# A change to a kernel

A Trainium2 kernel in raw Bass. Each change is traced through the code before it is run; then its result is given, and at the end why.

## The inputs

From the reference program:

~~~python
D_MODEL = 2048
BATCH = 1
SEQ = 256
DEPTH = 1
DEC_BATCH = 8
DEC_SEQ = 16
PAST_LEN = 128
CHUNK = 64
HEAD_DIM = 128
A_HEADS = 8
A_LEFT_CHUNKS = 8
A_WINDOW = A_LEFT_CHUNKS * CHUNK
REL_CLIP = 128
B_HEADS = 8
FOX_QBLOCK = 128
A_WIDTH = A_HEADS * HEAD_DIM
B_WIDTH = B_HEADS * HEAD_DIM
PEER_HEADS = 8
PEER_NKEYS = 128
PEER_EXPERTS = PEER_NKEYS * PEER_NKEYS
PEER_TOPK = 16
PEER_QDIM = 256
PEER_HALF = PEER_QDIM // 2
PEER_TOK_BLOCK = 64
FORGET_BIAS_INIT = 3.0
EPS = 1e-6
IN_SPLITS = (A_WIDTH, A_WIDTH, A_WIDTH, B_WIDTH, B_WIDTH, B_WIDTH, B_HEADS, D_MODEL, D_MODEL)
IN_WIDTH = sum(IN_SPLITS)
ATT_SCALE = HEAD_DIM ** -0.5
kernel_name = "hybrid_stream_chunkband_fox_peer_step"
_drawn_inputs = setup_inputs
def setup_inputs(seed: int = 0) -> dict:
    key = jax.random.key(seed)
    ks = jax.random.split(key, 24)
    nrm = lambda k, shape, scale: jax.random.normal(k, shape, jnp.float32) * scale
    la = min(A_WINDOW, PAST_LEN)
    return {
        "x_prompt": nrm(ks[0], (BATCH, SEQ, D_MODEL), 1.0),
        "x_sample": nrm(ks[1], (DEC_BATCH, DEC_SEQ, D_MODEL), 1.0),
        "cache_a_k": nrm(ks[2], (DEPTH, DEC_BATCH, la, A_HEADS, HEAD_DIM), 1.0),
        "cache_a_v": nrm(ks[3], (DEPTH, DEC_BATCH, la, A_HEADS, HEAD_DIM), 1.0),
        "cache_b_k": nrm(ks[4], (DEPTH, DEC_BATCH, PAST_LEN, B_HEADS, HEAD_DIM), 1.0),
        "cache_b_v": nrm(ks[5], (DEPTH, DEC_BATCH, PAST_LEN, B_HEADS, HEAD_DIM), 1.0),
        "cache_b_lf": jax.nn.log_sigmoid(FORGET_BIAS_INIT + nrm(ks[6], (DEPTH, DEC_BATCH, PAST_LEN, B_HEADS), 1.0)),
        "ln1": 1.0 + nrm(ks[7], (DEPTH, D_MODEL), 0.02),
        "w_in": nrm(ks[8], (DEPTH, D_MODEL, IN_WIDTH), D_MODEL ** -0.5),
        "b_f": FORGET_BIAS_INIT + nrm(ks[9], (DEPTH, B_HEADS), 0.5),
        "qn_a": 1.0 + nrm(ks[10], (DEPTH, HEAD_DIM), 0.02),
        "kn_a": 1.0 + nrm(ks[11], (DEPTH, HEAD_DIM), 0.02),
        "qn_b": 1.0 + nrm(ks[12], (DEPTH, HEAD_DIM), 0.02),
        "kn_b": 1.0 + nrm(ks[13], (DEPTH, HEAD_DIM), 0.02),
        "rel_bias": nrm(ks[14], (DEPTH, A_HEADS, 2 * REL_CLIP + 1), 0.1),
        "w_br_a": nrm(ks[15], (DEPTH, A_WIDTH, D_MODEL), A_WIDTH ** -0.5),
        "w_br_b": nrm(ks[16], (DEPTH, B_WIDTH, D_MODEL), B_WIDTH ** -0.5),
        "w_out": nrm(ks[17], (DEPTH, D_MODEL, D_MODEL), D_MODEL ** -0.5),
        "ln2": 1.0 + nrm(ks[18], (DEPTH, D_MODEL), 0.02),
        "w_pq": nrm(ks[19], (DEPTH, D_MODEL, PEER_HEADS * PEER_QDIM), D_MODEL ** -0.5),
        "sub_keys": nrm(ks[20], (DEPTH, 2, PEER_NKEYS, PEER_HALF), PEER_HALF ** -0.5),
        "peer_u": nrm(ks[21], (DEPTH, PEER_EXPERTS, D_MODEL), D_MODEL ** -0.5),
        "peer_v": nrm(ks[22], (DEPTH, PEER_EXPERTS, D_MODEL), PEER_HEADS ** -0.5),
    }
def setup_inputs(seed=0):
    import zlib
    import numpy as np
    out = dict(_drawn_inputs(seed))
    spreads = {}
    factors = {'ln1': 2.809, 'qn_a': 6.964, 'qn_b': 5.464, 'kn_b': 2.753, 'rel_bias': 3.186, 'ln2': 4.038}
    for name, (base, spread) in spreads.items():
        noise = np.random.default_rng([zlib.crc32(name.encode()), seed]).standard_normal(out[name].shape)
        drawn = base * np.exp(spread * noise) if base else spread * noise
        out[name] = __import__('jax').numpy.asarray(drawn.astype(out[name].dtype))
    for name, factor in factors.items():
        out[name] = (out[name] * factor).astype(out[name].dtype)
    return out
~~~

## The kernel

This version passes the check below. Parts that the changes do not touch are left out, as marked.

~~~python
from contextlib import ExitStack
import concourse.bass as bass
# ... lines 3 to 8 stand in the diff
P = 128
D = 2048
KT = D // P
TT = 3
T = TT * P
CW = 512
HC = CW // P
NCH = D // CW
KP = 4
NP = KT // KP
HEADS = 8
GROUPS = HEADS // HC
WIDTH = HEADS * P
STREAMS = 8
SQ = P // STREAMS
CHUNK = 64
TOPK = 16
PH = 8
SLOTS = PH * TOPK
TURN = 4
TURNS = SLOTS // TURN
IDX = 4
DC = D // 2
QUAD = 4
QUADS = P // QUAD
UBUF = (8, 6)
STEPS = 9
FEW = TOPK // 2
RANK = 2 * P
# ... lines 38 to 43 stand in the diff
OUT_HALVES = (2, 2, 2, 2)
QUERY_HALVES = (2, 2, 0, 0)
HEAD_SLOTS = SLOTS // NCH
CONSTS = 15
EPS = 1e-6
ATT_SCALE = float(P) ** -0.5
MASKED = -1e30
FCOL = 6 * WIDTH
GCOL = FCOL + HEADS
CHUNKS = 6 * GROUPS + 5 * NCH
GATES, OUT, PQ = 6 * GROUPS, 6 * GROUPS + 3 * NCH, 6 * GROUPS + 4 * NCH
class Count:
    def __init__(self, sem, by=1):
        self.sem, self.value, self.by = sem, 0, by
    def inc(self, ins):
        ins.then_inc(self.sem, self.by)
        self.value += self.by
class Place:
    def __init__(self):
        self.halves = 0
    @property
    def turns(self):
        return self.halves // 2
    def first(self, tau):
        return tau == 0
    def next(self, halves):
        steps = [divmod(self.halves + k, 2) for k in range(halves)]
        self.halves += halves
        return steps
class Front:
    def __init__(self, sem, name, tiles, chunk0, streams):
        self.tiles, self.n, self.tokens, self.chunk0, self.streams = tiles, len(tiles), len(tiles) * P, chunk0, streams
        self.v_bank = 1 if streams else 0
        self.blocks = 2 if streams else 3
        self.segments = [(0, 2)] if streams else [(0, 1), (1, 2)]
        self.own = slice(tiles[0], tiles[-1] + 1)
        self.x_loaded = sem(f"x_loaded_{name}")
        self.xT_loaded = sem(f"xT_loaded_{name}")
        self.x_squared = sem(f"x_squared_{name}")
        self.rstd_ready = sem(f"rstd_ready_{name}")
        self.f_done = sem(f"f_done_{name}")
        self.z_each = sem(f"z_each_{name}")
        self.z_ready = sem(f"z_ready_{name}")
        self.z_steps = sem(f"z_steps_{name}")
        self.lf_ready = sem(f"lf_ready_{name}")
        self.xT_scaled = sem(f"xT_scaled_{name}")
        self.proj_read = sem(f"proj_read_{name}")
# ... lines 91 to 123 left out
    def after(self, c, s=NP - 1):
        return NP * (self.chunk0 + c) + s + 1 + NP
class Experts:
    def __init__(self, sem, name, first, turns, urow, vrow):
# ... lines 128 to 130 left out
        self.u_free = sem(f"u_free_{name}")
# ... lines 132 to 135 left out
class Prompt:
    def __init__(self, sem, urow, vrow, dense, ES):
        self.urow, self.vrow, self.dense = urow, vrow, dense
        own = [sem(f"u_loaded{n}_r") for n in range(6)]
        self.u_loaded = own[:2] + ES.u_loaded + ES.v_loaded + own[2:]
        self.u_base = [0] * 2 + [16 * SLOTS // 2] * 2 + [16 * SLOTS // 4] * 4 + [0] * 4
        self.v_loaded = [sem(f"v_loaded{n}_r") for n in range(len(vrow))]
        self.u_free = sem("u_free_r")
# ... lines 144 to 147 left out
        self.pair_placed = sem("pair_placed")
        self.act_turned = sem("act_turned")
        self.act_placed = sem("act_placed")
        self.grid_made = sem("grid_made")
        self.apart = sem("apart")
        self.j_hot = sem("j_hot")
        self.i_hot = sem("i_hot")
        self.a_hot = sem("a_hot")
# ... lines 156 to 160 left out
def build(nc, a):
    with ExitStack() as ctx:
# ... lines 163 to 166 left out
        bigs = sb("bigs", [P, 8 * D])
        bigr = sb("bigr", [P, 9 * D])
        hr = sb("hr", [P, 2 * D])
        yTr = sb("yTr", [P, 2 * D])
        spare = sb("spare", [P, 3 * DC])
        rows = bigs[:, 0:4 * D].rearrange("p (n d) -> p n d", n=4)
        xTs = bigs[:, 4 * D:5 * D].rearrange("p (k n) -> p k n", k=KT)
        yTs = bigs[:, 5 * D:6 * D]
        xn2s = bigs[:, 6 * D:7 * D]
        hs = bigs[:, 7 * D:8 * D]
        wring = bigr[:, 0:4 * D].rearrange("p (a b c) -> p a b c", a=NP, b=KP)
        xTr = bigr[:, 4 * D:6 * D].rearrange("p (k n) -> p k n", k=KT)
        work = bigr[:, 6 * D:9 * D]
        stage = sb("stage", [P, 2, CW])
# ... lines 181 to 205 left out
        eidx_s = sb("eidx_s", [P, SLOTS], U32)
        gates_s = sb("gates_s", [P, SLOTS])
        idxnow = sb("idxnow", [P, IDX, TURN], U32)
        pair = fold[:, 0:4 * P].rearrange("p (t n s) -> p t n s", t=2, n=2)
        pairT = [fold[:, n * P:(n + 2) * P].rearrange("p (n s) -> p n s", n=2) for n in (6, 18)]
        rdots, ractT, gates_r = (fold[:, n * P:(n + 2) * P].rearrange("p (t s) -> p t s", t=2) for n in (8, 12, 14))
        hidx, eidx_r = (fold[:, n * P:(n + 2) * P].bitcast(U32).rearrange("p (t s) -> p t s", t=2) for n in (10, 4))
        iotaP = fold[:, 16 * P:17 * P]
# ... lines 214 to 232 left out
        made = sem("made")
        biasS_loaded = sem("biasS_loaded")
        biasR_loaded = sem("biasR_loaded")
        masksS_ready = sem("masksS_ready")
        masksR_ready = sem("masksR_ready")
        ln2_loaded = sem("ln2_loaded")
        lf_stored = sem("lf_stored")
        ss_ready = sem("ss_ready")
        root_done = sem("root_done")
        cache_loaded = [sem("ck_loaded"), sem("cv_loaded")]
        best_ready = sem("best_ready")
        gate_exp = sem("gate_exp")
        picked = sem("picked")
        y_stored = sem("y_stored")
        dve_order = sem("dve_order")
        sp_turn = sem("sp_turn")
        pool_turn = sem("pool_turn")
        S = Front(sem, "s", (2,), 0, True)
        R = Front(sem, "r", (0, 1), CHUNKS, False)
        def lay(F, xT, att, y, h, mixed, xn2, prob):
            F.xT, F.h = xT, h
            F.yT = y.rearrange("p (s j n) -> p s j n", s=2, j=HEADS)
            w = HC * F.tokens
            F.qT, F.kT = (att[:, i * w:(i + 1) * w].rearrange("p (j n) -> p j n", j=HC) for i in range(2))
            F.v = att[:, 2 * w:3 * w].rearrange("p (t c) -> p t c", t=F.n)
            F.lfb = att[:, 3 * w:4 * w].rearrange("p (t j n) -> p t j n", t=F.n, j=HC)
            F.mT = mixed[:, 0:KT * F.tokens].rearrange("p (k n) -> p k n", k=KT)
            F.gate = mixed[:, KT * F.tokens:KT * F.tokens + 2 * F.n * CW].rearrange("p (s t c) -> p s t c", s=2, t=F.n)
            F.xn2 = xn2
            F.pkeys = y.rearrange("p (t b n) -> p t b n", t=F.n, b=2 * PH)
            F.pqT = normed[:, 0:F.n, :].rearrange("p t c -> p (t c)").rearrange("p (j n) -> p j n", j=HC)
            F.prob, F.probT = (prob[:, i * 6 * P:i * 6 * P + 2 * F.blocks * P].rearrange("p (w n) -> p w n", w=2)
                               for i in range(2))
        lay(S, xTs, hs[:, :], yTs[:, :], hs[:, :].rearrange("p (t d) -> p t d", t=1), work,
            xn2s[:, :].rearrange("p (t d) -> p t d", t=1), pwork)
        lay(R, xTr, hr[:, :], yTr[:, :], hr[:, :].rearrange("p (t d) -> p t d", t=2), work,
            work[:, 0:2 * D].rearrange("p (t d) -> p t d", t=2), pwork)
        ckT = work[:, 0:2 * D].rearrange("p (j b n) -> p j b n", j=HC, b=STREAMS)
        cv = yTr[:, :].rearrange("p (j b n) -> p j b n", j=HC, b=STREAMS)
        biasS = work[:, 2 * D:3 * D].rearrange("p (w h n) -> p w h n", w=2, h=HEADS)
        biasR = work[:, 0:D].rearrange("p (w h n) -> p w h n", w=2, h=HEADS)
        ln2b = spare[:, 0:D]
        S.junk, R.junk = rows[:, 0, :], work[:, 0:D]
        xTs_flat = xTs[:, :, :].rearrange("p k n -> p (k n)")
        xTr_flat = xTr[:, :, :].rearrange("p k n -> p (k n)")
        wflat = wring[:, :, :, :].rearrange("p a b c -> p a (b c)")
        ES = Experts(sem, "s", 2 * SLOTS, TURNS, [rows[:, n, :] for n in (0, 1)],
# ... lines 280 to 289 stand in the diff
            return n % UBUF[0] if t == 0 else (0, 1, 8, 9, 10, 11)[n % UBUF[1]]
        def landed(k):
            return ER.u_base[ring(k)] + 16 * sum(ring(m) == ring(k) for m in range(k + 1))
        def last_dot(u, end=2 * SLOTS):
            return max(m for m in range(end) if ring(m) == u)
        block = ctx.enter_context(nc.Block())
        @block.sync
        def _(sp):
            def chunk(n, pieces):
                for s, (w, k0, col) in enumerate(pieces):
                    sp.wait_ge(piece_done, NP * n + s + 1)
                    if not isinstance(n, int):
                        sp.sem_inc(sp_turn, 1)
                    src = w[k0 * P:(k0 + KP) * P, bass.ds(col, CW)].rearrange("(k p) c -> p k c", p=P)
                    sp.dma_start(wring[:, s, :, :], src).then_inc(w_loaded[s], 16)
            def full(w, col):
                return [(w, KP * s, col) for s in range(NP)]
            sp.dma_start(ln1s[:, :], a["ln1"]).then_inc(S.xT_loaded, 16)
            sp.dma_start(xTs[:, :, :], a["xTs"].rearrange("p (k n) -> p k n", k=KT)).then_inc(S.xT_loaded, 16)
            for F in (S, R):
                c0 = F.chunk0
                for G in range(2 * GROUPS):
                    br, g = G // GROUPS, G % GROUPS
                    for c in range(3):
                        chunk(c0 + 3 * G + c, full(a["w_in"], (3 * br + c) * WIDTH + g * CW))
                        if F is S and G == 0 and c == 0:
                            sp.dma_start(S.h, a["x"][2 * P:T, :].rearrange("(t p) d -> p t d", p=P)
                                         ).then_inc(S.x_loaded, 16)
                with sp.Fori(0, NCH) as i:
                    n = i * 3 + (c0 + GATES)
                    chunk(n, full(a["w_in"], GCOL + i * CW))
                    chunk(n + 1, full(a["w_in"], GCOL + D + i * CW))
                    chunk(n + 2, [(a["w_br_a"], 0, i * CW), (a["w_br_a"], KP, i * CW),
                                  (a["w_br_b"], 0, i * CW), (a["w_br_b"], KP, i * CW)])
                sp.wait_ge(F.y_copied, 2 * HEADS)
                sp.wait_ge(F.v_stored, 16 * 2 * GROUPS * F.n)
                sp.dma_start(F.h, a["x"][F.tiles[0] * P:(F.tiles[-1] + 1) * P, :].rearrange("(t p) d -> p t d", p=P)
                             ).then_inc(F.x_again, 16)
                with sp.Fori(0, NCH) as i:
                    chunk(i + (c0 + OUT), full(a["w_out"], i * CW))
                with sp.Fori(0, NCH) as i:
                    chunk(i + (c0 + PQ), full(a["w_pq"], i * CW))
            sp.wait_ge(ES.v_free, len(ES.vrow) + SLOTS)
            sp.dma_start(a["y"][2 * P:T, :], hs[:, :]).then_inc(y_stored, 16)
            for i in range(P):
# ... lines 335 to 342 stand in the diff
            for t in range(2):
                sp.wait_ge(ER.y_summed, 2 * (t + 1))
                sp.wait_ge(ER.v_free, SLOTS * (t + 1))
                sp.dma_start(a["y"][t * P:(t + 1) * P, :], R.h[:, t, :]).then_inc(y_stored, 16)
            sp.wait_ge(y_stored, 16 * TT)
        @block.gpsimd
        def _(pool):
            order = Count(made)
            def link(ins):
                order.inc(ins)
                pool.wait_ge(made, order.value)
            def select(m, keep, base, pattern, rows_by, fill):
                return pool.affine_select(out=m, in_=m, compare_op=keep, fill=fill, base=base, pattern=pattern,
                                          channel_multiplier=rows_by)
            for dst, src in ((bfs[:, :], a["b_f"].partition_broadcast(P)),
                             (wf[:, :, :], a["w_f"].rearrange("p (k h) -> p k h", k=KT)),
                             (clf[:, :, :], a["clf"].rearrange("p (h b) -> p h b", h=HEADS)),
                             (subT[:, :, :], a["subT"].rearrange("p (s n) -> p s n", s=2)),
                             (gains[:, 0, :], a["qn_a"].partition_broadcast(P)),
                             (gains[:, 1, :], a["kn_a"].partition_broadcast(P)),
                             (gains[:, 2, :], a["qn_b"].partition_broadcast(P)),
                             (gains[:, 3, :], a["kn_b"].partition_broadcast(P))):
                pool.dma_start(dst, src).then_inc(small_loaded, 16)
            link(pool.memset(ident[:, :], 0.0))
            link(select(ident[:, :], ALU.not_equal, 0, [[-1, P]], 1, 1.0))
            link(pool.memset(tri[:, :], 1.0))
            link(select(tri[:, :], ALU.is_ge, 0, [[1, P]], -1, 0.0))
            link(pool.memset(stri[:, :], 1.0))
            link(select(stri[:, :], ALU.is_gt, 0, [[-1, P]], 1, 0.0))
            starts, ends = [[-SQ, STREAMS], [0, SQ]], [[SQ, STREAMS], [0, SQ]]
            link(pool.tensor_copy(triB[:, :], tri[:, :]))
            link(select(triB[:, :].rearrange("p (b n) -> p b n", b=STREAMS), ALU.is_ge, 0, starts, 1, 0.0))
            link(pool.tensor_scalar_mul(ntri[:, :], tri[:, :], -1.0))
            link(pool.tensor_scalar_mul(ntriB[:, :], triB[:, :], -1.0))
            link(pool.iota(ranks[:, :], pattern=[[RANK, TOPK + 1]], base=0, channel_multiplier=0))
            link(pool.memset(maskC[:, :], 0.0))
            link(select(maskC[:, :], ALU.is_ge, 0, [[-1, P]], 1, MASKED))
            link(pool.tensor_copy(maskO[:, :], maskC[:, :]))
            link(select(maskO[:, :].rearrange("p (b n) -> p b n", b=STREAMS), ALU.is_gt, SQ, ends, -1, MASKED))
            assert order.value == CONSTS
            pool.wait_ge(piece_done, NP + 3)
            for w, rel in enumerate(("relC", "relD")):
                pool.dma_start(biasS[:, w, :, :], a[rel].rearrange("p (h n) -> p h n", h=HEADS)
                               ).then_inc(biasS_loaded, 16)
            def load_caches(G):
                half = HC * STREAMS * P
                lo = (G % GROUPS) * half
                k, w = (("ckT_a", "cv_a"), ("ckT_b", "cv_b"))[G // GROUPS]
                for sm, dst, src, used in ((cache_loaded[0], ckT, a[k], S.st_done), (cache_loaded[1], cv, a[w], S.y_done)):
                    if G:
                        pool.wait_ge(used, HC * G)
                    elif used is S.y_done:
# ... lines 395 to 417 left out
            pool.iota(iotaP, pattern=[[1, P]], base=0, channel_multiplier=0,
                      allow_small_or_imprecise_dtypes=True).then_inc(ER.grid_made, 1)
# ... lines 420 to 430 left out
            def turn(E, tau, at, first=False):
                if not first:
                    pool.wait_ge(E.u_free, tau * TURN)
                    pool.sem_inc(pool_turn, 1)
                pool.tensor_copy(idxnow[:, at, :], eidx_s[:, bass.ds(tau * TURN, TURN)]).then_inc(E.idx_now, 1)
                pool.wait_ge(E.idx_now, tau + 1)
                NU, NV = len(E.urow), len(E.vrow)
                for s in range(TURN):
                    gather(E, a["peer_u"], E.urow[s % NU], E.u_loaded[s % NU], E.u_free, tau * TURN + s + 1,
                           idxnow[:, at, s:s + 1])
                    if not first:
                        gather_v(E, tau - 1, (at - 1) % IDX, s)
            def gather_v(E, tau, at, s):
                NV = len(E.vrow)
                gather(E, a["peer_v"], E.vrow[s % NV], E.v_loaded[s % NV], E.v_free, tau * TURN + s + 1,
                       idxnow[:, at, s:s + 1])
            pool.wait_ge(picked, 1)
            turn(ES, 0, 0, first=True)
            for tau in range(1, IDX):
                turn(ES, tau, tau)
            pool.wait_ge(picked, NCH)
            with pool.Fori(1, ES.turns // IDX) as m:
                for q in range(IDX):
                    turn(ES, m * IDX + q, q)
            for s in range(TURN):
                gather_v(ES, ES.turns - 1, IDX - 1, s)
            for k in range(2 * SLOTS):
                t, s = divmod(k, SLOTS)
# ... lines 459 to 461 left out
                if 2 <= k < 4:
                    pool.wait_ge(ES.u_free, SLOTS + k - 1)
                elif 4 <= k < UBUF[0]:
                    pool.wait_ge(ES.v_free, SLOTS + k - 3)
                elif t and u >= UBUF[0] and s < UBUF[1]:
                    pool.wait_ge(piece_done, R.after(PQ + NCH - 1, s - 2))
                elif k >= UBUF[0]:
                    pool.wait_ge(ER.u_free, last_dot(u, k) + 1)
# ... lines 470 to 473 left out
            for k in range(2 * SLOTS):
                t, s = divmod(k, SLOTS)
                if k >= VBUF:
                    pool.wait_ge(ER.v_free, k - VBUF + 1)
                elif k == VBUF - 1:
                    pool.wait_ge(ER.u_free, last_dot(1) + 1)
# ... lines 480 to 486 left out
        def _(pe):
# ... lines 488 to 510 left out
            def group(F, G, fill):
# ... lines 512 to 549 left out
                def scores(j):
# ... lines 551 to 570 left out
                    elif last is None:
# ... lines 572 to 631 left out
            def front(F):
# ... lines 633 to 643 left out
                def gates_and_branches(i, filled=False):
# ... lines 645 to 657 left out
                    for t in range(n):
                        pe.wait_ge(F.mixed, i * n + t + 1)
                        pe.wait_ge(F.m_placed, i * n + t + 1)
                        for j in range(HC):
                            last = pe.transpose(ps[:, 6 + t % 2, j * P:(j + 1) * P], stage[:, t, j * P:(j + 1) * P],
# ... lines 663 to 668 left out
                def turn_h(i):
                    for t in range(n):
# ... lines 671 to 674 left out
                        for j in range(HC):
                            last = pe.transpose(ps[:, 6 + u % 2, j * P:(j + 1) * P], stage[:, t, j * P:(j + 1) * P],
# ... lines 677 to 695 left out
                def turn_pq(i):
                    turn_tiles(F, n * i, F.pq_read, F.pq_turned, F.pq_placed, lambda t: stage[:, t, :])
# ... lines 698 to 720 left out
            def scatter(t):
                for q in range(QUADS):
                    g = QUADS * t + q
                    b = g % 2
                    pe.wait_ge(ER.i_hot, g + 1)
                    pe.wait_ge(ER.a_hot, g + 1)
                    if g >= 2:
                        pe.wait_ge(ER.g_placed, g - 1)
                    for n in range(QUAD):
                        last = mm(ps[:, 4 + b, n * P:(n + 1) * P], hot_a[t][:, b, n, :], hot_i[:, b, n, :],
                                  start=(n == 0), stop=True, **sk)
                    last.then_inc(ER.g_done, 1)
            def dense():
                pe.wait_ge(ER.g_placed, 2 * QUADS)
# ... lines 735 to 750 left out
        def _(act):
# ... lines 752 to 756 left out
            def expert_gelu(E, tau):
                act.wait_ge(E.u_free, tau * TURN + (TURN + len(E.urow)))
# ... lines 759 to 771 left out
            def log_sigmoid(F):
                z, w = lfw[:, 0, F.own, :], lfw[:, 1, F.own, :]
                act.wait_ge(F.z_ready, 1)
                act.activation(w, z, ACT.Abs).then_inc(F.z_steps, 1)
                act.wait_ge(F.z_steps, 1)
                act.activation(w, w, ACT.Exp, scale=-1.0).then_inc(F.z_steps, 1)
                act.wait_ge(F.z_steps, 2)
                act.activation(w, w, ACT.Ln, bias=1.0).then_inc(F.z_steps, 1)
            def front(F, experts):
# ... lines 781 to 783 left out
                def place(u0, dst, turned, placed):
                    for t in range(n):
                        act.wait_ge(turned, u0 + t + 1)
                        act.activation(dst[:, :, t * P:(t + 1) * P], blocks(6 + (u0 + t) % 2), ACT.Copy
                                       ).then_inc(placed, 1)
                def scale(t):
                    return rstd[:, 0, t0 + t:t0 + t + 1]
                for G in range(2 * GROUPS):
                    H0, br, cols = HC * G, "ab"[G // GROUPS], slice((G % GROUPS) * CW, (G % GROUPS + 1) * CW)
                    for c in range(2):
                        act.wait_ge(piece_done, F.after(3 * G + c))
                        for t in range(n):
# ... lines 796 to 798 left out
                            act.activation(stage[:, t, :], ps[:, 2 * c + t, :], ACT.Copy, scale=scale(t)
# ... lines 800 to 810 left out
                    for t in range(n):
                        act.activation(F.v[:, t, :], ps[:, F.v_bank + t, :], ACT.Copy, scale=scale(t)).then_inc(F.proj_read, 1)
# ... lines 813 to 825 left out
                    def copy_cached(j):
                        if F.streams:
                            act.wait_ge(F.st_done, H0 + j + 1)
                            act.activation(cst[:, j % 2, :], ps[:, 3, 0:P], ACT.Copy).then_inc(F.st_copied, 1)
                    def exps(j):
                        act.wait_ge(F.max_ready, H0 + j + 1)
                        for w, (m, k) in enumerate(F.segments):
                            x = F.prob[:, j % 2, m * P:(m + k) * P]
                            last = act.activation(x, x, ACT.Exp, bias=nmax[:, j % 2, w:w + 1],
                                                  accum_out=rowsum[:, j % 2, w:w + 1])
                        last.then_inc(F.exp_done, 1)
                    def copy_probs(j):
                        act.wait_ge(F.pt_done, H0 + j + 1)
                        act.activation(F.probT[:, j % 2, :], ps[:, 6, 0:F.blocks * P], ACT.Copy
                                       ).then_inc(F.pt_copied, 1)
                    def copy_y(j):
                        H = H0 + j
                        act.wait_ge(F.y_done, H + 1)
                        act.activation(F.yT[:, H // HEADS, H % HEADS, :], ps[:, 7, 0:F.tokens], ACT.Copy
# ... lines 845 to 862 left out
                for i in range(NCH):
                    for s in range(2):
                        act.wait_ge(piece_done, i * (3 * NP) + F.after(GATES + s))
                        act.wait_ge(F.mix_read, i * (2 * n) + n * (s + 1))
                        for t in range(n):
                            act.activation(F.gate[:, s, t, :], ps[:, 2 * s + t, :], ACT.Sigmoid, scale=scale(t)
# ... lines 869 to 871 left out
                    for t in range(n):
                        act.wait_ge(F.m_turned, i * n + t + 1)
                        act.activation(F.mT[:, bass.ds(i * HC, HC), t * P:(t + 1) * P], blocks(6 + t % 2), ACT.Copy
                                       ).then_inc(F.m_placed, 1)
                    experts(PASS_HALVES[i][2])
                def place_h(i):
                    for t in range(n):
                        u = n * i + t
                        act.wait_ge(F.n_turned, u + 1)
                        act.activation(F.xT[:, i * HC:(i + 1) * HC, t * P:(t + 1) * P], blocks(6 + u % 2), ACT.Copy
# ... lines 882 to 894 left out
                def place_query(i):
                    for t in range(n):
# ... lines 897 to 900 left out
                        act.activation(F.pqT[:, :, t * P:(t + 1) * P], blocks(6 + u % 2), ACT.Copy
                                       ).then_inc(F.pq_placed, 1)
                def read_keys(i):
                    for t in range(n):
                        u = n * i + t
                        act.wait_ge(F.key_done, u + 1)
                        act.activation(F.pkeys[:, t, i * HC:(i + 1) * HC, :], blocks(4 + u % 2), ACT.Copy
                                       ).then_inc(F.key_read, 1)
                act.wait_ge(F.k_stored, 16 * 2 * GROUPS * n)
                for i in range(NCH):
                    act.wait_ge(piece_done, F.after(PQ + i))
                    for t in range(n):
                        if i:
                            act.wait_ge(F.pq_turned, n * (i - 1) + t + 1)
                        act.wait_ge(F.rstd_ready, 2)
                        act.activation(stage[:, t, :], ps[:, 2 * (i % 2) + t, :], ACT.Copy,
                                       scale=rstd[:, 1, t0 + t:t0 + t + 1]).then_inc(F.pq_read, 1)
                    if i == 0:
                        experts(OUT_HALVES[NCH - 1])
                    place_query(i)
                    experts(QUERY_HALVES[i])
                    read_keys(i)
            def gate_exps(k):
                t = (2, 0, 1)[k]
                act.wait_ge(best_ready, k + 1)
                act.activation(gates[t], gates[t], ACT.Exp).then_inc(gate_exp, 1)
            prepare(S)
            front(S, lambda *_: None)
            gate_exps(0)
            def stream_turns(halves):
                for tau, half in streams_place.next(halves):
                    if half:
                        expert_gelu(ES, tau)
            streams_place = Place()
            stream_turns(sum(PICK_HALVES))
            front(R, stream_turns)
            gate_exps(1)
            def place_pair(t):
                act.wait_ge(ER.pair_turned, t + 1)
                act.activation(pairT[t], ps[:, 6, 2 * t * P:(2 * t + 2) * P].rearrange("p (n t) -> p n t", n=2),
                               ACT.Copy).then_inc(ER.pair_placed, 1)
            def distances(q):
                b = q % 2
                if q >= 2:
                    act.wait_ge(ER.a_hot, q - 1)
                    act.wait_ge(ER.g_done, q - 1)
                for w, hot in ((1, hot_j), (0, hot_i)):
                    for n in range(QUAD):
                        last = act.activation(hot[:, b, n, :], iotaP, ACT.Abs, scale=-1.0,
                                              bias=pairT[0][:, w, q * QUAD + n:q * QUAD + n + 1])
                last.then_inc(ER.apart, 1)
            def hots(q):
                b = q % 2
                act.wait_ge(ER.apart, q + 1)
                act.activation(hot_j[:, b, :, :], hot_j[:, b, :, :], ACT.Relu, scale=-1.0, bias=1.0
                               ).then_inc(ER.j_hot, 1)
                act.activation(hot_i[:, b, :, :], hot_i[:, b, :, :], ACT.Relu, scale=-1.0, bias=1.0
                               ).then_inc(ER.i_hot, 1)
            def scaled(t, q):
                g = QUADS * t + q
# ... lines 961 to 970 stand in the diff
                act.wait_ge(ER.act_turned, t + 1)
                act.activation(ractT[:, t, :], ps[:, 7, t * P:(t + 1) * P], ACT.Copy).then_inc(ER.act_placed, 1)
                act.wait_ge(ER.act_placed, t + 1)
            def place_table(t, q):
                g = QUADS * t + q
                act.wait_ge(ER.g_done, g + 1)
                act.activation(table[t][:, :, q * QUAD:(q + 1) * QUAD],
                               ps[:, 4 + g % 2, :].rearrange("p (t i) -> p i t", t=QUAD), ACT.Copy
                               ).then_inc(ER.g_placed, 1)
            place_pair(0)
            prompt_gelu(0)
            act.wait_ge(y_stored, 16)
            act.wait_ge(ER.pair_placed, 1)
            act.wait_ge(ER.grid_made, 1)
            distances(0)
            hots(0)
            scaled(0, 0)
            for q in range(QUADS):
                if q + 1 < QUADS:
                    distances(q + 1)
                    hots(q + 1)
                    scaled(0, q + 1)
# ... lines 993 to 998 stand in the diff
                if q + 1 < QUADS:
                    scaled(1, q + 1)
                place_table(1, q)
        @block.vector
        def _(dve):
            order, roots = Count(dve_order), Count(root_done)
            def step(ins):
                order.inc(ins)
            def settle():
                dve.wait_ge(dve_order, order.value)
            def link(ins):
                step(ins)
                settle()
            def root(dst, src, work_, width):
                link(dve.tensor_scalar(src, src, 1.0 / width, EPS, ALU.mult, ALU.add))
                dve.reciprocal(dst, src).then_inc(ss_ready, 1)
                roots.value += 1
                dve.wait_ge(root_done, roots.value)
                link(dve.tensor_tensor(work_, dst, dst, ALU.mult))
                link(dve.tensor_tensor(work_, work_, src, ALU.mult))
                link(dve.tensor_scalar(work_, work_, -0.5, 1.5, ALU.mult, ALU.add))
                link(dve.tensor_tensor(dst, dst, work_, ALU.mult))
            dve.sem_inc(S.mix_read, 2 * S.n)
            dve.sem_inc(R.mix_read, 2 * R.n)
            def prepare(F):
                dve.wait_ge(F.xT_loaded, 32 if F is S else 16)
                for k in range(KT):
                    last = dve.tensor_scalar(F.xT[:, k, :], F.xT[:, k, :], ln1s[:, k:k + 1], None, ALU.mult)
                last.then_inc(F.xT_scaled, 1)
                if F is S:
                    dve.wait_ge(small_loaded, 16 * 8)
                    for c in (0, 2):
                        link(dve.tensor_scalar(gains[:, c, :], gains[:, c, :], ATT_SCALE, None, ALU.mult))
                dve.wait_ge(F.x_squared, F.n)
                root(rstd[:, 0, F.own], ssq[:, 0, F.own], nwork[:, F.own], D)
                dve.sem_inc(F.rstd_ready, 1)
            def forget_gate(F):
                dve.wait_ge(F.f_done, 1)
                for t in F.tiles:
                    dve.scalar_tensor_tensor(lfw[:, 0, t, :], ps[:, 5, t * HEADS:(t + 1) * HEADS],
                                             rstd[:, 0, t:t + 1], bfs[:, :], ALU.mult, ALU.add).then_inc(F.z_each, 1)
                dve.wait_ge(F.z_each, F.n)
                dve.sem_inc(F.z_ready, 1)
                dve.wait_ge(F.z_steps, 3)
                dve.scalar_tensor_tensor(lf[:, F.own, :], lfw[:, 0, F.own, :], 0.0, lfw[:, 1, F.own, :], ALU.min,
                                         ALU.subtract).then_inc(F.lf_ready, 1)
            def front(F, experts, between=None):
                n, t0 = F.n, F.tiles[0]
                for G in range(2 * GROUPS):
                    br, g, H0 = G // GROUPS, G % GROUPS, HC * G
                    for c in range(2):
                        for t in range(n):
# ... lines 1051 to 1053 left out
                            elif G:
                                dve.wait_ge(F.turned, 2 * n * G - n + t + 1)
                                dve.wait_ge(F.k_stored, 16 * n * G)
                            elif F is R:
                                dve.wait_ge(S.key_done, NCH)
                            link(dve.tensor_tensor(normed[:, t, :], stage[:, t, :], stage[:, t, :], ALU.mult))
# ... lines 1060 to 1062 left out
                        for t in range(n):
                            for j in range(HC):
                                blk = slice(j * P, (j + 1) * P)
                                last = dve.scalar_tensor_tensor(normed[:, t, blk], stage[:, t, blk],
# ... lines 1067 to 1083 left out
                    def bias(j):
# ... lines 1085 to 1094 left out
                        elif not br:
# ... lines 1096 to 1098 left out
                        elif F.streams:
# ... lines 1100 to 1123 left out
                    bias(0)
                    bias(1)
# ... lines 1126 to 1128 left out
                    bias(2)
                    norm(2)
                    experts(HALVES[G][3])
                    bias(3)
# ... lines 1133 to 1136 left out
                for i in range(NCH):
# ... lines 1138 to 1145 left out
                    for t in range(n):
                        dve.wait_ge(F.prod_ready, i * (2 * n) + 2 * n)
                        dve.wait_ge(F.m_placed, i * n + t + 1)
                        dve.tensor_tensor(stage[:, t, :], F.gate[:, 0, t, :], F.gate[:, 1, t, :], ALU.add
# ... lines 1150 to 1153 left out
                for i in range(NCH):
# ... lines 1155 to 1160 left out
                    for t in range(n):
# ... lines 1162 to 1164 left out
                        dve.tensor_tensor(stage[:, t, :], F.h[:, t, cols], ln2b[:, cols], ALU.mult).then_inc(F.h_ready, 1)
# ... lines 1166 to 1168 left out
                root(rstd[:, 1, t0:t0 + n], ssq[:, 1, t0:t0 + n], nwork[:, t0:t0 + n], D)
# ... lines 1170 to 1189 left out
            def pick(F, k, scratch, parts):
# ... lines 1191 to 1220 left out
                def places(i):
                    def run():
# ... lines 1223 to 1236 left out
                        step(dve.tensor_scalar(upper[:, slots], cij[:, 0, slots], float(RANK), float(FEW * RANK), ALU.is_equal,
# ... lines 1238 to 1250 left out
                def lookup(i, half):
                    def run():
                        slots = slice(ph * i * TOPK, ph * (i + 1) * TOPK)
                        n, width = ph * TOPK, TOPK + 1 - half
                        apart = room[:, 0:n * width]
                        link(dve.tensor_tensor(apart.rearrange("p (h k i) -> p h k i", h=ph, k=TOPK),
# ... lines 1257 to 1260 left out
                        link(dve.tensor_reduce(found, apart.rearrange("p (s i) -> p s i", i=width), AX, ALU.min))
# ... lines 1262 to 1297 left out
            def expert_turn(E, tau, xn, h, first=False, slots=range(TURN), between=None):
# ... lines 1299 to 1301 left out
                for s in slots:
                    u, per = s % NU, TURN // NU
                    dve.wait_ge(E.u_loaded[u], tau * (16 * per) + 16 * (s // NU + 1))
                    dve.scalar_tensor_tensor(E.urow[u], E.urow[u], 1.0, xn, ALU.mult, ALU.mult,
                                             accum_out=dots[:, s:s + 1]).then_inc(E.u_free, 1)
                    if not first:
                        add_row(E, tau, s, h)
                    if between:
                        between(3)
            def last_rows(E, tau, h, between):
                expert_acts(E, tau)
                for s in range(TURN):
                    add_row(E, tau, s, h)
                    between(2)
            prepare(S)
            front(S, lambda *_: None)
            dve.wait_ge(made, CONSTS)
            streams_place = Place()
            def stream_turns(halves, between=None):
                for tau, half in streams_place.next(halves):
                    expert_turn(ES, tau, S.xn2[:, 0, :], S.h[:, 0, :], first=streams_place.first(tau),
                                slots=range(half * TURN // 2, (half + 1) * TURN // 2), between=between)
            NU, NV = len(ES.urow), len(ES.vrow)
            dve.sem_inc(ES.u_free, NU)
            dve.sem_inc(ES.v_free, NV // 2)
            stages = pick(S, 0, work[:, D:D + DC], NCH)
            for i in range(NCH):
                for _ in range(STEPS):
                    stages.pop(0)()
                stream_turns(PICK_HALVES[i])
            stages.pop()()
            dve.sem_inc(ES.v_free, NV - NV // 2)
            stages = pick(R, 1, spare[:, D:D + DC], NCH)
            def pick_steps(count):
                for _ in range(count):
                    stages.pop(0)()
            front(R, stream_turns, pick_steps)
            assert TURNS == streams_place.turns
            last_rows(ES, TURNS, S.h[:, 0, :], pick_steps)
            finish_first = stages.pop()
            def dot(k):
                t, s = divmod(k, SLOTS)
                u = ring(k)
                dve.wait_ge(ER.u_loaded[u], landed(k))
                dve.scalar_tensor_tensor(ER.urow[u], ER.urow[u], 1.0, R.xn2[:, t, :], ALU.mult, ALU.mult,
                                         accum_out=rdots[:, t, s:s + 1]).then_inc(ER.u_free, 1)
            def prompt_acts(t):
                dve.wait_ge(ER.gelu_done, t + 1)
                dve.tensor_tensor(gates[t], rdots[:, t, :], gates[t], ALU.mult).then_inc(ER.acts_ready, 1)
            def hots(q):
                g = QUADS + q
                b = g % 2
# ... lines 1354 to 1362 stand in the diff
                v = k % VBUF
                h = R.h[:, t, DC:D]
                dve.wait_ge(ER.v_loaded[v], 16 * (k // VBUF + 1))
                if k:
                    dve.wait_ge(ER.v_free, k)
                dve.scalar_tensor_tensor(h, ER.vrow[v], gates[t][:, s:s + 1], h, ALU.mult, ALU.add
                                         ).then_inc(ER.v_free, 1)
            stages += pick(R, 2, spare[:, D:D + DC], NCH)
            for k in range(2 * SLOTS):
                dot(k)
# ... lines 1373 to 1389 stand in the diff
            dve.wait_ge(ER.d_done, P)
            for t in range(2):
                for c in range(2):
                    ht = R.h[:, t, c * CW:(c + 1) * CW]
                    dve.tensor_tensor(ht, ps[:, 2 * t + c, :], ht, ALU.add).then_inc(ER.y_summed, 1)
def kernel(x_prompt, x_sample, cache_a_k, cache_a_v, cache_b_k, cache_b_v, cache_b_lf, ln1, w_in, b_f,
           qn_a, kn_a, qn_b, kn_b, rel_bias, w_br_a, w_br_b, w_out, ln2, w_pq, sub_keys, peer_u, peer_v):
    import numpy as np
    import concourse.bacc as bacc
    from concourse.bass_utils import run_bass_kernel_spmd
    def tidy(z):
        return np.ascontiguousarray(z)
    x = np.concatenate([np.asarray(x_prompt)[0], np.asarray(x_sample).reshape(P, D)], axis=0)
    w_in0 = np.asarray(w_in)[0]
    table = np.asarray(rel_bias)[0]
    q, k = np.arange(P)[:, None], np.arange(P)[None, :]
    def spread(distance):
        return tidy(table[:, np.clip(distance, -P, P) + P].transpose(1, 0, 2).reshape(P, HEADS * P))
    def turned(z):
        return tidy(z.T.reshape(KT, P, -1).transpose(1, 0, 2).reshape(P, -1))
    def keys(c):
        return tidy(np.asarray(c)[0].transpose(3, 2, 0, 1).reshape(P, HEADS * STREAMS * P))
    def values(c):
        return tidy(np.asarray(c)[0].transpose(1, 2, 0, 3).reshape(P, HEADS * STREAMS * P))
    ins = {
        "x": x,
        "xTr": turned(x[:2 * P]), "xTs": turned(x[2 * P:]),
        "ln1": tidy(np.asarray(ln1)[0].reshape(KT, P).T),
        "ln2": tidy(np.asarray(ln2)[0]),
        "b_f": tidy(np.asarray(b_f)[0]),
        "w_f": tidy(w_in0[:, FCOL:GCOL].reshape(KT, P, HEADS).transpose(1, 0, 2).reshape(P, KT * HEADS)),
        "w_in": w_in0,
        "clf": tidy(np.asarray(cache_b_lf)[0].transpose(1, 2, 0).reshape(P, HEADS * STREAMS)),
        "subT": tidy(np.asarray(sub_keys)[0].transpose(2, 0, 1).reshape(P, 2 * P)),
        "qn_a": np.asarray(qn_a)[0], "kn_a": np.asarray(kn_a)[0],
        "qn_b": np.asarray(qn_b)[0], "kn_b": np.asarray(kn_b)[0],
        "relD": spread(q - k), "relL": spread(P + q - k), "relC": spread(P + q % SQ - k),
        "ckT_a": keys(cache_a_k), "ckT_b": keys(cache_b_k),
        "cv_a": values(cache_a_v), "cv_b": values(cache_b_v),
        "w_br_a": np.asarray(w_br_a)[0], "w_br_b": np.asarray(w_br_b)[0],
        "w_out": np.asarray(w_out)[0], "w_pq": np.asarray(w_pq)[0],
        "peer_u": np.asarray(peer_u)[0], "peer_v": np.asarray(peer_v)[0],
    }
    outs = {"y": (T, D), "k_a": (T, WIDTH), "v_a": (T, WIDTH), "k_b": (T, WIDTH), "v_b": (T, WIDTH), "lf": (T, HEADS)}
    nc = bacc.Bacc("TRN2", target_bir_lowering=False, num_devices=1)
    arrays, aps = {}, {}
# ... lines 1436 to 1443 left out
    S = TT * P - P
# ... lines 1445 to 1449 left out
    return (got["y"][:S].reshape(1, S, D), got["y"][S:].reshape(STREAMS, SQ, D),
# ... lines 1451 to 1453 left out
~~~

## The check

Each version is built for the chip and then run in the instruction-level simulator with its race detector on. The run must end, and the outputs must be finite and agree with the reference within bounds. A version can fail by a data race, a semaphore race, a deadlock, NaN or inf, wrong values, a read of memory that it has not written, or a refusal by the build. The simulator fills memory that was never written with NaN and refuses most reads of bytes that still belong to an earlier tile.

## Change 1, to the kernel above

~~~diff
--- before.py
+++ after.py
@@ -3,6 +3,7 @@
 from concourse import mybir
 F32 = mybir.dt.float32
 U32 = mybir.dt.uint32
+U8 = mybir.dt.uint8
 ALU = mybir.AluOpType
 ACT = mybir.ActivationFunctionType
 AX = mybir.AxisListType.X
@@ -38,6 +39,7 @@
 CANDS = TOPK + (TOPK - 1) * FEW
 VBUF = 5
 VD = 4
+EARLY = 16
 HALVES = ((2, 1, 2, 1, 1), (1, 1, 2, 1, 1), (1, 1, 2, 1, 1), (1, 2, 2, 1, 0))
 PICK_HALVES = (0, 1, 1, 0)
 PASS_HALVES = ((1, 1, 2), (4, 1, 2), (4, 1, 2), (4, 1, 2))
@@ -280,10 +282,12 @@
                      [rows[:, 2, :], rows[:, 3, :], xTs_flat, yTs[:, :]])
         ER = Prompt(sem, [spare[:, 0:D], work[:, 2 * D:3 * D]] + ES.urow + ES.vrow + [wflat[:, n, :] for n in range(NP)],
                     [yTr[:, n * DC:(n + 1) * DC] for n in range(4)] + [work[:, 2 * D + DC:3 * D]],
-                    [spare[:, n * DC:(n + 1) * DC] for n in range(3)] + [work[:, 2 * D:2 * D + DC]], ES)
+                    [spare[:, n * DC:(n + 1) * DC] for n in range(2)] + [work[:, 2 * D:2 * D + DC], spare[:, 2 * DC:]], ES)
         table = [bigs[:, :].rearrange("p (i t) -> p i t", t=P), bigr[:, 0:8 * D].rearrange("p (i t) -> p i t", t=P)]
         hot_j = stage[:, :, :].rearrange("p b (q n) -> p b q n", q=QUAD)
         hot_i = normed[:, :, :].rearrange("p b (q n) -> p b q n", q=QUAD)
+        early_j = [at.bitcast(U8).rearrange("p (b q n) -> p b q n", q=QUAD, n=P)[:, b, :, :]
+                   for at in (stage[:, :, :].rearrange("p b c -> p (b c)"), spare[:, 2 * DC:]) for b in range(EARLY // 2)]
         hot_a = [at[:, 0:2 * CW].rearrange("p (b q n) -> p b q n", b=2, q=QUAD) for at in (xTr_flat, pwork)]
         def ring(k):
             t, n = divmod(k, SLOTS)
@@ -335,8 +339,10 @@
                 b = i % VD
                 if i == 0:
                     sp.wait_ge(ER.u_free, last_dot(0) + 1)
+                elif i == 2:
+                    sp.wait_ge(ER.u_free, last_dot(1) + 1)
                 elif i == 3:
-                    sp.wait_ge(ER.u_free, last_dot(1) + 1)
+                    sp.wait_ge(ER.a_hot, QUADS + EARLY)
                 elif i >= VD:
                     sp.wait_ge(ER.d_done, i - VD + 1)
                 sp.dma_start(ER.dense[b], a["peer_v"][i * P:(i + 1) * P, 0:DC]).then_inc(ER.d_loaded[b], 16)
@@ -961,10 +967,22 @@
                 act.wait_ge(ER.j_hot, g + 1)
                 if t:
                     act.wait_ge(ER.g_done, g - 1)
+                hot = early_j[q % EARLY] if t else hot_j[:, g % 2, :, :]
                 for n in range(QUAD):
-                    last = act.activation(hot_a[t][:, g % 2, n, :], hot_j[:, g % 2, n, :], ACT.Copy,
+                    last = act.activation(hot_a[t][:, g % 2, n, :], hot[:, n, :], ACT.Copy,
                                           scale=ractT[:, t, q * QUAD + n:q * QUAD + n + 1])
                 last.then_inc(ER.a_hot, 1)
+            def early_distances(q):
+                if q >= 2:
+                    act.wait_ge(ER.j_hot, QUADS + q - 1)
+                for n in range(QUAD):
+                    last = act.activation(hot_i[:, q % 2, n, :], iotaP, ACT.Abs, scale=-1.0,
+                                          bias=pairT[1][:, 1, q * QUAD + n:q * QUAD + n + 1])
+                last.then_inc(ER.apart, 1)
+            def early_hot(q):
+                act.wait_ge(ER.apart, QUADS + q + 1)
+                act.activation(early_j[q], hot_i[:, q % 2, :, :], ACT.Relu, scale=-1.0, bias=1.0
+                               ).then_inc(ER.j_hot, 1)
             def prompt_gelu(t):
                 act.wait_ge(ER.u_free, SLOTS * (t + 1))
                 act.activation(rdots[:, t, :], rdots[:, t, :], ACT.Gelu).then_inc(ER.gelu_done, 1)
@@ -993,6 +1011,12 @@
                 place_table(0, q)
             gate_exps(2)
             place_pair(1)
+            act.wait_ge(ER.pair_placed, 2)
+            early_distances(0)
+            for q in range(EARLY):
+                if q + 1 < EARLY:
+                    early_distances(q + 1)
+                early_hot(q)
             prompt_gelu(1)
             scaled(1, 0)
             for q in range(QUADS):
@@ -1354,9 +1378,10 @@
                 grid = iotaP[:, :].unsqueeze(1).to_broadcast([P, QUAD, P])
                 def column(n):
                     return pairT[1][:, n, q * QUAD:(q + 1) * QUAD].unsqueeze(2).to_broadcast([P, QUAD, P])
-                dve.wait_ge(ER.a_hot, g - 1)
+                if q >= EARLY:
+                    dve.wait_ge(ER.a_hot, g - EARLY + 1)
+                    dve.tensor_tensor(early_j[q % EARLY], column(1), grid, ALU.is_equal).then_inc(ER.j_hot, 1)
                 dve.wait_ge(ER.g_done, g - 1)
-                dve.tensor_tensor(hot_j[:, b, :, :], column(1), grid, ALU.is_equal).then_inc(ER.j_hot, 1)
                 dve.tensor_tensor(hot_i[:, b, :, :], column(0), grid, ALU.is_equal).then_inc(ER.i_hot, 1)
             def add_half(k):
                 t, s = divmod(k, SLOTS)
@@ -1373,17 +1398,21 @@
                 if k == SLOTS + 1:
                     finish_first()
                     prompt_acts(0)
+                if k == 2 * SLOTS - UBUF[1]:
+                    dve.wait_ge(ER.pair_placed, 2)
+                    dve.wait_ge(ER.grid_made, 1)
+                    dve.wait_ge(ER.j_hot, QUADS + EARLY)
+                    dve.wait_ge(ER.i_hot, QUADS)
+                    for q in range(2):
+                        hots(q)
                 if k % 3 == 2 and len(stages) > 1:
                     stages.pop(0)()
             for stage_ in stages:
                 stage_()
             prompt_acts(1)
-            dve.wait_ge(ER.pair_placed, 2)
-            dve.wait_ge(ER.grid_made, 1)
-            dve.wait_ge(ER.j_hot, QUADS)
-            dve.wait_ge(ER.i_hot, QUADS)
             for q in range(QUADS):
-                hots(q)
+                if q >= 2:
+                    hots(q)
                 add_half(q)
             for k in range(QUADS, 2 * SLOTS):
                 add_half(k)
~~~

### Trace

1. The hunks in order:
 - Two names: `U8` and `EARLY = 16`.
 - `ER.dense` reordered: slot 2 becomes `work[:, 2 * D:2 * D + DC]` and slot 3 `spare[:, 2 * DC:]`. A list `early_j` of byte views over `stage` and `spare[:, 2 * DC:]` is added.
 - SP: the `last_dot(1)` wait moves from i = 3 to i = 2; i = 3 waits on `ER.a_hot`.
 - ACT `scaled`: tile 1 reads `early_j[q % EARLY]`. New `early_distances` and `early_hot` use `hot_i`, `apart`, `j_hot`.
 - ACT main line: 16 early quads run before `prompt_gelu(1)`.
 - DVE `hots`: writes `early_j[q % EARLY]` only for q >= 16; the `a_hot` wait changes.
 - DVE dot loop: `hots(0)` and `hots(1)` move to k = 250, with their waits; the later loop skips q < 2.

2. Shapes. `stage` is 2 x 512 fp32 = 4096 bytes per partition. `spare` is 3 * 1024 fp32, so `spare[:, 2 * DC:]` is 1024 fp32 = 4096 bytes. As U8, each is b = 8, q = 4, n = 128. The comprehension takes b in range(8) inside each buffer, so `early_j[0..7]` lie in `stage` and `early_j[8..15]` in `spare[:, 2 * DC:]`. One-hot values 0 and 1 are exact in U8. Both operands are in SBUF, written by ScalarE and VectorE, so no PSUM narrow-write rule applies. The space does not grow.

3. Dense slots 0 to 2. `urow[0]` is `spare[:, 0:D]`, covering slots 0 and 1. In tile 1 the ring is n % 6, so ring 0 is last at n = 126: `last_dot(0)` = 254, wait 255. Ring 1 is last at n = 127: `last_dot(1)` = 255, wait 256. Slot 2 is now the first half of `urow[1]`, and i = 2 waits for 256 dots. That is the right count, so slot 2 closes.

4. ACT's early quads. Does `early_distances(0)` overwrite a `hot_i` half still read by PE? `place_table(0, 31)` waited `g_done` >= 32, so every tile 0 matmul is complete. That also covers ACT's tile 0 reads of `hot_j` in `stage`, because `scatter(0)` waited for those `a_hot` counts.
 For q = 2, the wait is `j_hot` >= 32 + 1, met by `early_hot(0)`, the last reader of `hot_i[:, 0]`. For q = 15 it is 46, met by `early_hot(13)`. `early_hot(q)` waits `apart` >= 32 + q + 1: 33 at the first trip, 48 at the last, and tile 0 gave 32. The counts agree.

5. The pick scratch. `spare[:, D:D + DC]` is the same 4096 bytes as `early_j[8..15]`. Can a pick stage of tile 1 still be using it when `early_hot(8)` writes? ACT has passed `best_ready` >= 3 and `pair_placed` >= 2. The increments behind them, and the pick bodies, are among left-out lines, so the exact edge is unseen. The final stage was already run after the loop while SP could load the old slot 2 into these bytes at 255 dots; that gives no printed sign of trouble, but does not prove the ordering. Nothing decisive is printed against it.

6. Does DVE at k = 2 * 128 - 6 = 250 wait on something DVE itself must still supply? It needs `j_hot` >= 48, which ACT gives before `prompt_gelu(1)`, so the 256-dot wait is not in the way. ACT needs `best_ready` 3 and `pair_turned` 2. All stages except the last are popped at k % 3 == 2, 83 pops by k = 248. If the last stage raised `best_ready` or finished the pair, this would hang; its body is left out. No cycle is visible in the printed lines.
 `hots(1)` has g = 33 and waits `g_done` >= 32, met by tile 0. `i_hot` >= 32 is met by tile 0 as well. The `j_hot` increments pass from ACT to DVE after the wait for 48, so the two producers are ordered.

7. The `hots` loop for q >= 16. `QUADS` = 128 // 4 = 32.
 - q = 16: g = 48, writes `early_j[0]` after `a_hot` >= 33, i.e. after `scaled(1, 0)` read it. Correct reuse.
 - q = 23: writes `early_j[7]`, still `stage`.
 - q = 24: g = 56, waits `a_hot` >= 41, writes `early_j[8]`, the first 512 bytes of `spare[:, 2 * DC:]`.
 - q = 31: g = 63, waits `a_hot` >= 48, writes `early_j[15]`.
 So the second half of the ring goes back into `spare[:, 2 * DC:]` and is read by `scaled(1, 24)` through `scaled(1, 31)`, which raise `a_hot` to 57 through 64.

8. Who else owns those bytes then? SP at i = 3: b = 3, `sp.wait_ge(ER.a_hot, QUADS + EARLY)` is 48, then `sp.dma_start(ER.dense[b], ...)` with `dense[3]` = `spare[:, 2 * DC:]`. Count 48 means only that `scaled(1, 15)` is done, the first reader of `early_j[15]`. The second use of slots 8 to 15 is still ahead.

9. Could another edge keep that DMA behind the second use? SP's earlier waits at i = 0 and i = 2 are on `u_free` at 255 and 256, and all dots end before the q >= 2 loop starts; i = 1 has no wait. The first `d_done` wait is at i = 4, after the slot 3 DMA is issued. So nothing holds SP past `a_hot` = 48.
 Could the DVE write instead precede the DMA? `hots(24)` also waits `g_done` >= g - 1 = 55, and `scatter` waits `a_hot` >= 55 before g = 54. So DVE's write to `early_j[8]` cannot start before `a_hot` is 55, after the DMA's release at 48. DVE has no wait on `d_loaded[3]`, and neither does ACT in `scaled`. The DMA has no wait on `a_hot` 64.

10. Consequence. The DMA of 128 expert rows into `spare[:, 2 * DC:]` runs with no ordering against the DVE writes of q = 24 to 31 and the ACT reads of `scaled(1, 24..31)`. The Trainium skill's overview states that the engines run in parallel and synchronize only through semaphores, and its DMA page that data is known landed only at the full completion count, which neither DVE nor ACT consults here. If the DMA lands first, one-hot bytes later destroy `dense[3]`, read by `dense()` for i = 3; if late, the scatter weights are corrupted. Either order also spoils values, but the conflict itself comes first.

11. The remaining tail: `add_half` uses `vrow`, in `yTr` and `work[:, 2 * D + DC:3 * D]`, disjoint from dense slot 2. The skipped q < 2 still runs `add_half(0)` and `add_half(1)`. These close.

12. Ranking: the unordered slot 3 DMA against DVE writes and ACT reads of `early_j[8..15]` is present on every schedule and rests on printed lines. A hang at k = 250 is only possible through left-out lines. Wrong values would follow the same overlap. The forecast is a data race on `spare[:, 2 * DC:]`.

Verdict before the run: it fails with a data race (chance of passing: 4 in 100).

### Result

The version failed with a data race.

~~~text
RaceCondition: Single-core race (core 0)
WRITE(spare) without proper synchronization with prior op WRITE(spare) that updates d_loaded3 to 16, but this WRITE only waited on d_loaded3 >= 0. The prior op is SDMA packets on HWDGE queue of SP (qSPDynamicHW) engines 0,1,2,3,4,5,6,7,8,9,10,11,12,13,14,15 (#265 on engine 0).
Prior Instruction I-691 :  SP DMACopy wait:S[a_hot]>=48 out=[dt.float32@spare_set+2048:[[3072, 128], [1, 1024]]] in=[dt.float32@in_peer_v_set+786432:[[2048, 128], [1, 1024]]] queue=qSPDynamicHW mode=Copy oob_is_err=True cce_op=AluOpType.bypass single_packet=False ant_dge_precooked=True  update:S[d_loaded3]+=16
Current Instruction I-12709 : DVE TensorTensor wait:S[a_hot]>=41 out=[dt.uint8@spare_set+8192:[[12288, 128], [1, 512]]] in=[dt.float32@fold_set+2528:[[2560, 128], [1, 4], [0, 128]], dt.float32@fold_set+2048:[[2560, 128], [0, 4], [1, 128]]] op=AluOpType.is_equal  update:S[j_hot]++1
~~~

## Trying a fix

Steps 7 to 9 found this: I-691 is SP's i = 3 load, released at `a_hot` 48; I-12709 is `hots(24)`, waiting 41, at byte 8192 of `spare`, `early_j[8]`. SP must wait for `scaled(1, 31)`, count 64, covering every later write and read.

~~~diff
--- before.py
+++ after.py
@@ -343,5 +343,5 @@
                     sp.wait_ge(ER.u_free, last_dot(1) + 1)
                 elif i == 3:
-                    sp.wait_ge(ER.a_hot, QUADS + EARLY)
+                    sp.wait_ge(ER.a_hot, 2 * QUADS)
                 elif i >= VD:
                     sp.wait_ge(ER.d_done, i - VD + 1)
~~~

Count 64 comes after the last ACT read of `early_j[15]`, and each read follows its DVE write through `j_hot`. No cycle is printed: `scatter(1)` and `hots` need no dense load, and i = 4 waits on `d_done` anyway. All 32 quads of each tile raise `a_hot`, so 64 is reachable. The early writes over the pick scratch likely passed, as they precede the reported instruction, but left-out lines leave some risk. Chance of passing: 88 in 100.

The patched version passed the check.

The pass confirms that waiting for 64 removes the overlap and blocks nothing; it was not run on a chip. The patch cures the fault, and gives up the slot 3 load's overlap with `scaled(1, 16)` to `scaled(1, 31)`. "SP must wait" is false: sending q = 16 to 31 back to `early_j[0..7]`, in `stage`, with the reuse counts to match, would by the printed lines let 48 stand.

## Why change 1 failed

A buffer may pass to a DMA only after its last use, or a later write must wait until the DMA's data has landed, which its full completion count shows, and has been read; the Trainium skill's DMA page gives that count its meaning. Before the change, `hot_j` lay wholly in `stage`, no dense slot.

A chip could give wrong values: if the rows land first, the one-hot bytes overwrite `dense[3]`, and `dense()` starts only after `g_placed` reaches `2 * QUADS`.

The trace in hindsight. Steps 7 to 9 decided it: the ring's second trip comes after the release.

- Step 9, "cannot start before `a_hot` is 55": `hots(24)` writes `early_j` before its own `g_done` wait. The last `g_done` wait ahead of it is in `hots(23)`, `g_done` >= 54, so 54; still past 48.
- Step 6, "83 pops by k = 248": there are 83 chances, but each needs `len(stages) > 1`.
- Step 10, "Either order also spoils values": a load landing after `scaled(1, 31)` has read would spoil nothing.

Steps 5 and 6 rested on left-out lines. The patched version keeps the scratch sharing and the k = 250 waits and passes, so no race or hang was found there by the simulator.

To carry over. When a ring of buffers shares bytes with a DMA destination and is reused, check that the count releasing the DMA covers every trip through those bytes that does not itself wait until the DMA's data has landed and been read.
